# Rescheduling around the output projection: sample taps, tail copies, w_out residuals split between Pool and Vector, layer norm and swish interleaved by chunk, gate broadcasts moved to other PSUM banks

A Trainium2 kernel in raw Bass, reviewed for correctness before it was run.

## The reference

~~~python
import jax, jax.numpy as jnp
from jax import lax
import numpy as np
D_MODEL = 1024
BATCH = 1
SEQ = 1024
DEPTH = 1
DEC_BATCH = 8
DEC_SEQ = 8
PAST_LEN = 8192
PAGE_SIZE = 128
D_MIX = D_MODEL
W_A = D_MIX // 2
W_B = D_MIX - W_A
H_A = 8
H_B = 8
HD_B = W_B // H_B
D_IN = 2 * W_A + 2 * W_B
D_FF = 4 * D_MODEL
CONV_A_WIDTH = 31
CONV_B_WIDTH = 4
RG_C = 8.0
EPS = 1e-6
kernel_name = "hymba_conformer_rglru_adaln_decoder_step"
def rms_norm(x, g):
    xf = x.astype(jnp.float32)
    y = xf * lax.rsqrt(jnp.mean(xf * xf, axis=-1, keepdims=True) + EPS)
    return (y * g.astype(jnp.float32)).astype(x.dtype)
def layer_norm(x, g, b):
    xf = x.astype(jnp.float32)
    mu = jnp.mean(xf, axis=-1, keepdims=True)
    xc = xf - mu
    var = jnp.mean(xc * xc, axis=-1, keepdims=True)
    y = xc * lax.rsqrt(var + EPS) * g.astype(jnp.float32) + b.astype(jnp.float32)
    return y.astype(x.dtype)
def causal_dwconv(x, buf, w, b):
    k, c = w.shape
    xp = jnp.concatenate([buf.astype(x.dtype), x], axis=1)
    y = lax.conv_general_dilated(xp, w[:, None, :].astype(x.dtype), window_strides=(1,),
                                 padding='VALID', dimension_numbers=('NWC', 'WIO', 'NWC'),
                                 feature_group_count=c)
    return y + b, xp[:, xp.shape[1] - (k - 1):]
def rg_lru(x, h0, w_ga, b_ga, w_gx, b_gx, lam, reset_first):
    bsz, t, w = x.shape
    xh = x.reshape(bsz, t, H_B, HD_B)
    gate_a = jnp.einsum('bthi,hij->bthj', xh, w_ga).reshape(bsz, t, w) + b_ga
    gate_x = jnp.einsum('bthi,hij->bthj', xh, w_gx).reshape(bsz, t, w) + b_gx
    log_a = -RG_C * jax.nn.sigmoid(gate_a.astype(jnp.float32)) * jax.nn.softplus(-lam.astype(jnp.float32))
    a = jnp.exp(log_a)
    mult = jnp.sqrt(-jnp.expm1(2.0 * log_a))
    if reset_first:
        mult = mult.at[:, 0].set(1.0)
    bterm = mult * jax.nn.sigmoid(gate_x.astype(jnp.float32)) * x.astype(jnp.float32)
    if h0 is not None:
        bterm = bterm.at[:, 0].add(a[:, 0] * h0.astype(jnp.float32))
    def combine(l, r):
        a1, b1 = l
        a2, b2 = r
        return a1 * a2, a2 * b1 + b2
    _, h = lax.associative_scan(combine, (a, bterm), axis=1)
    return h.astype(x.dtype), h[:, -1].astype(x.dtype)
def trunk(x, c, bufs_a, bufs_b, hs, reset_first, w_ada, b_ada, g_mix, w_in, b_in,
          conv_a_w, conv_a_b, ln_a_g, ln_a_b, conv_b_w, conv_b_b,
          w_gate_a, b_gate_a, w_gate_x, b_gate_x, lru_lambda, w_out,
          g_ffn, w_up, w_down, g_final):
    new_a, new_b, new_h = [], [], []
    sc = jax.nn.silu(c)
    for l in range(DEPTH):
        mod = (jnp.einsum('bd,de->be', sc, w_ada[l]) + b_ada[l])[:, None, :]
        sh_m, sc_m, gt_m, sh_f, sc_f, gt_f = jnp.split(mod, 6, axis=-1)
        h = rms_norm(x, g_mix[l]) * (1 + sc_m) + sh_m
        u = jnp.einsum('btd,de->bte', h, w_in[l]) + b_in[l]
        u_val, u_glu, u_rec, u_y = jnp.split(u, [W_A, 2 * W_A, 2 * W_A + W_B], axis=-1)
        ga = u_val * jax.nn.sigmoid(u_glu)
        ca, nba = causal_dwconv(ga, bufs_a[l], conv_a_w[l], conv_a_b[l])
        ya = jax.nn.silu(layer_norm(ca, ln_a_g[l], ln_a_b[l]))
        cb, nbb = causal_dwconv(u_rec, bufs_b[l], conv_b_w[l], conv_b_b[l])
        hb, hlast = rg_lru(cb, None if hs is None else hs[l], w_gate_a[l], b_gate_a[l],
                           w_gate_x[l], b_gate_x[l], lru_lambda[l], reset_first)
        yb = hb * jax.nn.gelu(u_y)
        mix = jnp.einsum('bte,ed->btd', jnp.concatenate([ya, yb], axis=-1), w_out[l])
        x = x + gt_m * mix
        h2 = rms_norm(x, g_ffn[l]) * (1 + sc_f) + sh_f
        ff = jnp.square(jax.nn.relu(jnp.einsum('btd,df->btf', h2, w_up[l])))
        x = x + gt_f * jnp.einsum('btf,fd->btd', ff, w_down[l])
        new_a.append(nba)
        new_b.append(nbb)
        new_h.append(hlast)
    y = rms_norm(x, g_final)
    return y, jnp.stack(new_a), jnp.stack(new_b), jnp.stack(new_h)
def setup_inputs(seed: int = 0) -> dict:
    key = jax.random.key(seed)
    ks = jax.random.split(key, 40)
    f32 = jnp.float32
    def nrm(k, shape, scale):
        return jax.random.normal(k, shape, f32) * scale
    u = jax.random.uniform(ks[0], (DEPTH, W_B), f32, 0.9, 0.999)
    a_base = u ** (1.0 / RG_C)
    lru_lambda = jnp.log(a_base) - jnp.log1p(-a_base)
    return {
        "x_prompt": nrm(ks[1], (BATCH, SEQ, D_MODEL), 1.0),
        "x_sample": nrm(ks[2], (DEC_BATCH, DEC_SEQ, D_MODEL), 1.0),
        "c_prompt": nrm(ks[3], (BATCH, D_MODEL), 1.0),
        "c_sample": nrm(ks[4], (DEC_BATCH, D_MODEL), 1.0),
        "state_conv_a": nrm(ks[5], (DEPTH, DEC_BATCH, CONV_A_WIDTH - 1, W_A), 1.0),
        "state_conv_b": nrm(ks[6], (DEPTH, DEC_BATCH, CONV_B_WIDTH - 1, W_B), 1.0),
        "state_lru_h": nrm(ks[7], (DEPTH, DEC_BATCH, W_B), 0.5),
        "w_ada": nrm(ks[8], (DEPTH, D_MODEL, 6 * D_MODEL), D_MODEL ** -0.5),
        "b_ada": nrm(ks[9], (DEPTH, 6 * D_MODEL), 0.02),
        "g_mix": 1.0 + nrm(ks[10], (DEPTH, D_MODEL), 0.02),
        "w_in": nrm(ks[11], (DEPTH, D_MODEL, D_IN), D_MODEL ** -0.5),
        "b_in": nrm(ks[12], (DEPTH, D_IN), 0.02),
        "conv_a_w": nrm(ks[13], (DEPTH, CONV_A_WIDTH, W_A), CONV_A_WIDTH ** -0.5),
        "conv_a_b": nrm(ks[14], (DEPTH, W_A), 0.02),
        "ln_a_g": 1.0 + nrm(ks[15], (DEPTH, W_A), 0.02),
        "ln_a_b": nrm(ks[16], (DEPTH, W_A), 0.02),
        "conv_b_w": nrm(ks[17], (DEPTH, CONV_B_WIDTH, W_B), CONV_B_WIDTH ** -0.5),
        "conv_b_b": nrm(ks[18], (DEPTH, W_B), 0.02),
        "w_gate_a": nrm(ks[19], (DEPTH, H_B, HD_B, HD_B), HD_B ** -0.5),
        "b_gate_a": nrm(ks[20], (DEPTH, W_B), 0.02),
        "w_gate_x": nrm(ks[21], (DEPTH, H_B, HD_B, HD_B), HD_B ** -0.5),
        "b_gate_x": nrm(ks[22], (DEPTH, W_B), 0.02),
        "lru_lambda": lru_lambda,
        "w_out": nrm(ks[23], (DEPTH, D_MIX, D_MODEL), D_MIX ** -0.5),
        "g_ffn": 1.0 + nrm(ks[24], (DEPTH, D_MODEL), 0.02),
        "w_up": nrm(ks[25], (DEPTH, D_MODEL, D_FF), D_MODEL ** -0.5),
        "w_down": nrm(ks[26], (DEPTH, D_FF, D_MODEL), D_FF ** -0.5),
        "g_final": 1.0 + nrm(ks[27], (D_MODEL,), 0.02),
    }
def reference(x_prompt, x_sample, c_prompt, c_sample, state_conv_a, state_conv_b, state_lru_h,
              w_ada, b_ada, g_mix, w_in, b_in, conv_a_w, conv_a_b, ln_a_g, ln_a_b,
              conv_b_w, conv_b_b, w_gate_a, b_gate_a, w_gate_x, b_gate_x, lru_lambda,
              w_out, g_ffn, w_up, w_down, g_final):
    bp = x_prompt.shape[0]
    zeros_a = jnp.zeros((DEPTH, bp, CONV_A_WIDTH - 1, W_A), x_prompt.dtype)
    zeros_b = jnp.zeros((DEPTH, bp, CONV_B_WIDTH - 1, W_B), x_prompt.dtype)
    y_prompt, pa, pb, ph = trunk(
        x_prompt, c_prompt, zeros_a, zeros_b, None, True,
        w_ada, b_ada, g_mix, w_in, b_in, conv_a_w, conv_a_b, ln_a_g, ln_a_b,
        conv_b_w, conv_b_b, w_gate_a, b_gate_a, w_gate_x, b_gate_x, lru_lambda,
        w_out, g_ffn, w_up, w_down, g_final)
    y_sample, sa, sb, sh = trunk(
        x_sample, c_sample, state_conv_a, state_conv_b, state_lru_h, False,
        w_ada, b_ada, g_mix, w_in, b_in, conv_a_w, conv_a_b, ln_a_g, ln_a_b,
        conv_b_w, conv_b_b, w_gate_a, b_gate_a, w_gate_x, b_gate_x, lru_lambda,
        w_out, g_ffn, w_up, w_down, g_final)
    return (y_prompt, y_sample, pa, pb, ph, sa, sb, sh)
_drawn_inputs = setup_inputs
def setup_inputs(seed=0):
    import zlib
    import numpy as np
    out = dict(_drawn_inputs(seed))
    spreads = {}
    factors = {'g_mix': 2.956,
     'conv_a_b': 8.0,
     'ln_a_g': 22.406,
     'ln_a_b': 23.601,
     'b_gate_a': 8.0,
     'b_gate_x': 8.0,
     'g_ffn': 3.649,
     'g_final': 9.787}
    for name, (base, spread) in spreads.items():
        noise = np.random.default_rng([zlib.crc32(name.encode()), seed]).standard_normal(out[name].shape)
        drawn = base * np.exp(spread * noise) if base else spread * noise
        out[name] = __import__('jax').numpy.asarray(drawn.astype(out[name].dtype))
    for name, factor in factors.items():
        out[name] = (out[name] * factor).astype(out[name].dtype)
    return out
~~~

## The kernel before

This version passed the check below.

Parts that the change does not touch are left out, as marked.

~~~python
from contextlib import ExitStack
import concourse.bass as bass
from concourse import mybir
F32 = mybir.dt.float32
F32R = mybir.dt.float32r
ALU = mybir.AluOpType
ACT = mybir.ActivationFunctionType
AX = mybir.AxisListType
P = 128
D = 1024
KD = D // P
SEQ = 1024
NB, TB = 8, 8
SMP = NB * TB
TOK = SEQ + SMP
NT = SEQ // P + 1
WA = 512
J = WA // P
KA, KB = 31, 4
FF = 4096
FI = 4
NBLK = FF // (FI * P)
CH = 384
NC = 3
CW = [CH, CH, TOK - 2 * CH]
PROMPT2 = SEQ - 2 * CH
GA_P = KA - 1 + SEQ
GA_S = KA - 1 + TB
GA_W = GA_P + NB * GA_S
RB_P = KB - 1 + SEQ
RB_S = KB - 1 + TB
RB_W = RB_P + NB * RB_S
STEPS_A = KA + 2
EPS = 1e-6
N_ROWS_PAR = 15
C_BIN, C_BADA, C_GMIX, C_GFFN, C_CAB, C_LNG, C_LNB, C_CBB, C_BGA, C_BGX, C_LAM, C_CBW = (
    0, 16, 64, 72, 80, 84, 88, 92, 96, 100, 104, 108)
N_PAR = C_CBW + KB * J
M_SHM, M_SCM, M_GTM, M_SHF, M_SCF, M_GTF = (8 * i for i in range(6))
GW = 512
ADA0 = 4
ADA_G = 6 * D // GW
C_LO = 32
W_OUT0 = 16
W_MLP0 = W_OUT0 + KD
def trunk(nc, x_prompt, x_sample, c_prompt, c_sample, state_conv_a, state_conv_b, state_lru_h,
# ... lines 47 to 50 left out
    with ctx:
        def sb(name, shape, dt=F32):
            return ctx.enter_context(nc.sbuf_tensor(name, shape, dt))
        def shared(*layouts):
            out = {}
            for n, layout in enumerate(layouts):
                scope = ExitStack()
                for name, shape, dt in layout:
                    out[name] = scope.enter_context(nc.sbuf_tensor(name, shape, dt))
# ... lines 60 to 64 left out
        def sem(name):
            return ctx.enter_context(nc.semaphore(name))
# ... lines 67 to 117 left out
        ps = ctx.enter_context(nc.psum_tensor("ps", [P, 8, 512], F32))
# ... lines 119 to 182 left out
        def _(sp):
# ... lines 184 to 249 left out
            mlp(NBLK - 1, True)
            sp.wait_ge(hi_ready, W_MLP0 + 8 * NBLK)
            sp.wait_ge(lo_ready, W_MLP0 + 8 * NBLK)
            sp.dma_start(raw[:, 0, :], g_final.partition_broadcast(P)).then_inc(gf_in, 16)
            for t in range(NT):
                sp.wait_ge(fin_y, t + 1)
# ... lines 256 to 259 left out
        def _(pool):
# ... lines 261 to 265 left out
            pool.memset(eps[:, :], EPS).then_inc(pool_set, 1)
            pool.memset(ga[:, :, 0:KA - 1], 0.0).then_inc(ga_ready, 1)
            pool.memset(rec[:, :, 0:KB - 1], 0.0).then_inc(pool_set, 1)
            pool.memset(wg[:, :, :, :], 0.0).then_inc(pool_set, 1)
            def lo(n, slot, dst, hi):
                pool.wait_ge(hi_ready, n + 1)
                pool.tensor_tensor(dst, raw[:, slot, :], hi.bitcast(F32), ALU.subtract).then_inc(lo_ready, 1)
            def strip_lo(n, slot, used, count):
                wait(pool, used, count)
                lo(n, slot, w_lo[:, slot, :], w_hi[:, slot, :])
            def split_ada(q, slot):
                pool.wait_ge(ada_hi, q + 1)
                pool.tensor_tensor(aw_lo[:, slot, :], raw_ada[:, slot, :],
                                   aw_hi[:, slot, :].bitcast(F32), ALU.subtract).then_inc(ada_lo, 1)
            pool.wait_ge(ada0_used, 4 * ADA0)
            strip_lo(0, 0, strip_a, 0)
# ... lines 282 to 284 left out
            def product(j):
                pool.wait_ge(evac_b, NC * (j + 1))
                pool.wait_ge(evac_a, NC * (j + 1))
                pool.tensor_tensor(ga[:, j, KA - 1:GA_P], ga[:, j, KA - 1:GA_P], sg[:, 0:SEQ],
                                   ALU.mult).then_inc(ga_ready, 1)
                pool.tensor_tensor(ga_s[:, j, :, KA - 1:GA_S], ga_s[:, j, :, KA - 1:GA_S],
                                   sg[:, SEQ:TOK].rearrange("p (b t) -> p b t", t=TB),
                                   ALU.mult).then_inc(ga_ready, 1)
            def sample_taps(j, slot):
                pool.wait_ge(ga_ready, 2 * j + 3)
                wait(pool, smp_sum, j - 1)
                for t in range(TB):
                    last = pool.tensor_tensor(prod_v[:, slot, :, t, :], ga_s[:, j, :, t:t + KA],
                                              caw_j[:, bass.ds(j, 1), :].broadcast_to([P, NB, KA]), ALU.mult)
                last.then_inc(smp_ready, 1)
            def step(m, glu, first, last):
                if not last:
                    strip_lo(2 * m + 2, 0, strip_a, NC * (m + 1))
                split_ada(4 * m + 2, 0)
                split_ada(4 * m + 3, 1)
                if glu and first:
                    product(m)
                    pool.wait_ge(sa_cp, 2)
                    pool.wait_ge(tr_done, NT)
                    sample_taps(m, 0)
                if not last:
                    strip_lo(2 * m + 3, 1, strip_b, NC * (m + 1))
                    split_ada(4 * m + 4, 0)
                if glu and not first:
                    product(m)
                if not last:
                    split_ada(4 * m + 5, 1)
                if glu and not first:
                    sample_taps(m, m % 2)
            step(0, True, True, False)
            for m in range(1, J):
                step(m, True, False, False)
            pool.wait_ge(ga_ready, 2 * J + 1)
            for j in range(J):
                pool.tensor_copy(tail_a[:, j, :].rearrange("p (b s) -> p b s", b=NB), ga_s[:, j, :, TB:GA_S])
            pool.tensor_copy(tail_p[:, :, :], ga[:, :, SEQ:GA_P]).then_inc(tails, 1)
            with pool.Fori(J, 2 * J - 1) as m:
                step(m, False, False, False)
            step(2 * J - 1, False, False, True)
            pool.wait_ge(evac_a, 2 * J * NC)
            pool.wait_ge(evac_b, 2 * J * NC)
            for j in range(J):
                pool.tensor_copy(tail_b[:, j, :].rearrange("p (b s) -> p b s", b=NB), rec_s[:, j, :, TB:RB_S])
            pool.tensor_copy(tail_bp[:, :, :], rec[:, :, SEQ:RB_P]).then_inc(tails, 1)
            pool.wait_ge(st_tr, 5)
            pool.wait_ge(ada_evac, ADA_G)
            for g, row0 in ((0, M_GTM), (1, M_GTF)):
                for k in range(KD):
                    last = pool.tensor_copy(gt_tok[:, g, k, :].rearrange("p (b t) -> p b t", t=TB),
                                            mod[:, row0 + k, 1:9].unsqueeze(2).broadcast_to([P, NB, TB]))
            last.then_inc(tails, 1)
            pool.wait_ge(yb_done, J)
            pool.wait_ge(conva_tap, STEPS_A * J)
            for k in range(KD):
                lo(W_OUT0 + k, k % 2, wb_lo[:, k, :], wb_hi[:, k, :])
            lo(W_MLP0, 0, w_lo[:, 0, :], w_hi[:, 0, :])
            lo(W_MLP0 + 1, 1, w_lo[:, 1, :], w_hi[:, 1, :])
            def mlp(b, last):
                n = W_MLP0 + 2 + 8 * b
                pool.wait_ge(tile_done, NT * (b + 1))
                lo(n, 0, wb_lo[:, 0, :], wb_hi[:, 0, :])
                lo(n + 1, 1, wb_lo[:, 1, :], wb_hi[:, 1, :])
                strip_lo(n + 2, 0, up_done, 12 * b + 3)
                lo(n + 3, 1, wb_lo[:, 2, :], wb_hi[:, 2, :])
                lo(n + 4, 0, wb_lo[:, 3, :], wb_hi[:, 3, :])
                strip_lo(n + 5, 1, up_done, 12 * b + 6)
                if not last:
                    strip_lo(n + 6, 0, up_done, 12 * b + 9)
# ... lines 358 to 362 left out
        def _(act):
            ordered = [0]
            def own(ins):
                ordered[0] += 1
                ins.then_inc(act_ord, 1)
                act.wait_ge(act_ord, ordered[0])
            def load_rows(dst, src, s):
# ... lines 370 to 384 left out
            act.wait_ge(c_in, 32)
            act.activation(ld_c[:, 1, :], ld_c[:, 0, :], ACT.Sigmoid).then_inc(c_sig, 1)
            act.wait_ge(c_tr, 1)
            act.wait_ge(c_zero, 1)
            act.activation(stk[:, :, 0:9], ps[:, 0, 0:9 * KD].rearrange("p (k c) -> p k c", c=9), ACT.Copy).then_inc(c_cp, 1)
            def norm(n, t, src, junk, wait_free):
                wait_free()
# ... lines 392 to 395 left out
            def modulate(n, t, scale, shift0, slot, free):
                hf = xn[:, slot, :].rearrange("p (k c) -> p k c", c=P)
                if t < NT - 1:
                    act.wait_ge(tr_done, n + 1)
                    wait(act, nlo_done, free)
                    for k in range(4, KD):
                        last = act.activation(hf[:, k, :], ps[:, bank_pair(n) + 1, (k - 4) * P:(k - 3) * P],
# ... lines 403 to 406 left out
                act.wait_ge(hf_d, n + 1)
                act.activation(act_hi[:, :, t * P:t * P + rows[t]], hf[:, :, 0:rows[t]], ACT.Copy).then_inc(nhi_done, 1)
            def hi(n, slot, dst, loaded):
                act.wait_ge(raw_in[slot], loaded)
# ... lines 411 to 467 left out
            def chunk_out(c, src_bank, dst_p, dst_s, func, bias, done):
                if c < 2:
                    act.activation(dst_p(c * CH, CH), ps[:, src_bank, 0:CH], func, bias=bias).then_inc(done, 1)
                else:
                    act.activation(dst_p(c * CH, PROMPT2), ps[:, src_bank, 0:PROMPT2], func, bias=bias)
# ... lines 473 to 480 left out
            def rec_out(c, bank, j, done):
                chunk_out(c, bank, lambda o, w: rec[:, j, KB - 1 + o:KB - 1 + o + w], rec_s[:, j, :, KB - 1:RB_S],
                          ACT.Identity, par[:, bass.ds(C_BIN + 2 * J + j, 1)], done)
            def gelu_out(c, bank, j, done):
                chunk_out(c, bank, lambda o, w: gel[:, j, o:o + w],
                          gel[:, j, SEQ:TOK].rearrange("p (b t) -> p b t", t=TB), ACT.Gelu_apprx_tanh,
                          par[:, bass.ds(C_BIN + 3 * J + j, 1)], done)
            def step(m, first, last, out_a, out_b):
                if not first:
                    wait_apart(act, ada_used, 4 * m)
                    group_rows(m + ADA0 - 1, 6)
                for c in range(NC):
                    if c == 2 and not first:
                        wait_apart(act, ada_tr, m + ADA0)
                        group_out(m + ADA0 - 1, 7, 0)
                    wait_apart(act, strip_a, NC * m + c + 1)
                    out_a(c, 2 if first and c == 2 else c % 2)
                if not last:
                    act.wait_ge(raw_in[0], 16 * (m + 2))
                    act.activation(w_hi[:, 0, :], raw[:, 0, :], ACT.Copy).then_inc(hi_ready, 1)
                ada_split(m, 2)
                ada_split(m, 3)
                for c in range(NC):
                    wait_apart(act, strip_b, NC * m + c + 1)
                    out_b(c, (c + 1) % 2)
                if not last:
                    act.wait_ge(raw_in[1], 16 * (m + 2))
                    act.activation(w_hi[:, 1, :], raw[:, 1, :], ACT.Copy).then_inc(hi_ready, 1)
                if not last:
                    ada_split(m + 1, 0)
                    ada_split(m + 1, 1)
            def glu_step(j, first):
                def out_b(c, bank):
                    if c == 0:
                        act.wait_ge(ga_ready, 2 * j + 1)
                    gate_out(c, bank, j)
                step(j, first, False, lambda c, bank: value_out(c, bank, j), out_b)
            def rec_step(q):
                step(q + J, False, False, lambda c, bank: rec_out(c, bank, 2 * q, evac_a),
                     lambda c, bank: rec_out(c, bank, 2 * q + 1, evac_b))
            def gelu_step(q, last):
                step(q + J + J // 2, False, last, lambda c, bank: gelu_out(c, bank, 2 * q, evac_a),
                     lambda c, bank: gelu_out(c, bank, 2 * q + 1, evac_b))
            glu_step(0, True)
            with act.Fori(1, J) as j:
                glu_step(j, False)
            with act.Fori(0, J // 2) as q:
                rec_step(q)
            act.wait_ge(smp_sum, J)
            gelu_step(0, False)
            gelu_step(1, True)
            act.wait_ge(ada_used, 4 * 2 * J)
            group_rows(ADA_G - 1, 6)
            act.wait_ge(ada_tr, ADA_G)
            group_out(ADA_G - 1, 7, 0)
            act.wait_ge(k_done, 3 + 8)
            act.wait_ge(strip_b, NC * 2 * J)
            act.wait_ge(ada_used, 4 * 2 * J)
            def layer_norm(c):
                t0, w = c * CH, CW[c]
                act.wait_ge(xc_done, c + 1)
                if c == 0:
                    act.wait_ge(staged_out, 16 * 5)
                act.activation(sq[:, :, 0:w], conv_a[:, :, t0:t0 + w], ACT.Square).then_inc(sq_done, 1)
                act.wait_ge(var_done, c + 1)
                act.activation(rstd[:, t0:t0 + w], ps[:, 7, 0:w], ACT.Sqrt, bias=eps[:, :]).then_inc(sd_done, 1)
            def yb_hi(j):
                act.activation(act_hi[:, J + j, 0:SEQ], gel[:, j, 0:SEQ], ACT.Copy)
                act.activation(stk[:, J + j, 0:SMP], gel[:, j, SEQ:TOK], ACT.Copy).then_inc(yhi_done, 1)
            act.wait_ge(convb_tap, 2 * KB * J)
            act.wait_ge(tails, 2)
            for j in range(J):
                for c in range(NC):
                    act.wait_ge(gate_a, NC * j + c + 1)
                    act.activation(m_t[j][:, c * CH:c * CH + CW[c]], ps[:, c, 0:CW[c]], ACT.Tanh, scale=0.5,
                                   bias=hb[:, 0, j:j + 1]).then_inc(evac_a, 1)
                act.wait_ge(evac_a, NC * (2 * J + j + 1))
                act.activation(a_t[j], m_t[j], ACT.Exp, scale=k4[:, 1, j:j + 1], bias=k4[:, 1, j:j + 1]).then_inc(a_done, 1)
                act.wait_ge(a_done, j + 1)
                act.activation(m_t[j], m_t[j], ACT.Tanh, scale=k4[:, 0, j:j + 1], bias=k4[:, 0, j:j + 1]).then_inc(th_done, 1)
                wait(act, q_done, j)
                for c in range(NC):
                    act.wait_ge(gate_x, NC * j + c + 1)
# ... lines 564 to 568 left out
            def staged(n, dst, bank, r):
                act.wait_ge(st_tr, n + 1)
                act.activation(dst, ps[0:r, bank, :], ACT.Copy).then_inc(st_cp, 1)
                act.wait_ge(st_cp, n + 1)
            act.wait_ge(ada_lo, 4 * 2 * J)
            half_rows = 4 * (KA - 1)
            staged(0, stage[0:KA - 1, 2, :], 6, KA - 1)
            act.dma_start(ca_prompt[0, 0], stage[0:KA - 1, 2, :]).then_inc(staged_out, 16)
            for h in range(2):
                staged(1 + h, stage[0:half_rows, h, :], 7 - h, half_rows)
                act.dma_start(ca_sample[0, 4 * h:4 * h + 4].rearrange("b s c -> (b s) c"),
                              stage[0:half_rows, h, :]).then_inc(staged_out, 16)
            staged(3, stage[64:64 + KB - 1, 2, :], 7, KB - 1)
            act.dma_start(cb_prompt[0, 0], stage[64:64 + KB - 1, 2, :]).then_inc(staged_out, 16)
            staged(4, stage[32:32 + NB * (KB - 1), 2, :], 6, NB * (KB - 1))
            act.dma_start(cb_sample[0].rearrange("b s c -> (b s) c"),
                          stage[32:32 + NB * (KB - 1), 2, :]).then_inc(staged_out, 16)
            for c in range(NC):
                layer_norm(c)
            act.wait_ge(yb_done, J)
            for k in range(2):
                hi(W_OUT0 + k, k % 2, wb_hi[:, k, :], 16 * ((W_OUT0 + k) // 2 + 1))
            for j in range(J):
                yb_hi(j)
            act.wait_ge(st_tr, 6)
            act.activation(stage[0:9, 3, :], ps[0:9, 6, :], ACT.Copy).then_inc(st_cp, 1)
            act.wait_ge(st_cp, 6)
            act.dma_start(h_prompt[0], stage[0:1, 3, :]).then_inc(staged_out, 16)
            act.dma_start(h_sample[0], stage[1:9, 3, :]).then_inc(staged_out, 16)
            for k in range(2, 4):
                hi(W_OUT0 + k, k % 2, wb_hi[:, k, :], 16 * ((W_OUT0 + k) // 2 + 1))
            for c in range(NC):
                t0, w = c * CH, CW[c]
                act.wait_ge(xs_done, c + 1)
                wait(act, ya_done, c)
                act.activation(sq[:, :, 0:w], conv_a[:, :, t0:t0 + w], ACT.Sigmoid).then_inc(sig_done, 1)
                if c > 0:
                    hi(W_OUT0 + 2 + 2 * c, 0, wb_hi[:, 2 + 2 * c, :], 16 * ((W_OUT0 + 2 + 2 * c) // 2 + 1))
                    hi(W_OUT0 + 3 + 2 * c, 1, wb_hi[:, 3 + 2 * c, :], 16 * ((W_OUT0 + 3 + 2 * c) // 2 + 1))
                act.wait_ge(ya_done, c + 1)
                n = w if c < 2 else PROMPT2
                ins = act.activation(act_hi[:, 0:J, t0:t0 + n], conv_a[:, :, t0:t0 + n], ACT.Copy)
                if c == 2:
                    ins = act.activation(stk[:, 0:J, 0:SMP], conv_a[:, :, SEQ:TOK], ACT.Copy)
                ins.then_inc(yhi_done, 1)
            def gates_out(first, bank_p, bank_s):
                act.wait_ge(gt_mm, first + 1)
                act.activation(gt_p[:, :], ps[:, bank_p:bank_p + 2, :].rearrange("p a b -> p (a b)"), ACT.Copy).then_inc(gt_cp, 1)
                act.wait_ge(gt_mm, first + 2)
                act.activation(gt_s[:, :], ps[0:SMP, bank_s:bank_s + 2, :].rearrange("p a b -> p (a b)"), ACT.Copy).then_inc(gt_cp, 1)
            gates_out(0, 0, 2)
            strip_hi(W_MLP0, 0, strip_a, 0)
            strip_hi(W_MLP0 + 1, 1, strip_b, 0)
            act.wait_ge(staged_out, 16 * 7)
            act.wait_ge(sc_done, 2)
            for t in range(NT):
                n = NT + t
                if t > 0:
                    modulate(n - 1, t - 1, sc_f, M_SHF, 1, n - 1)
                def free():
                    act.wait_ge(rmw_done, t + 1)
                    act.wait_ge(tr_done, n)
                norm(n, t, x2, xn[:, 0, :], free)
            modulate(2 * NT - 1, NT - 1, sc_f, M_SHF, 1, 0)
            def mlp(b, last):
                n = W_MLP0 + 2 + 8 * b
                half = W_MLP0 // 2 + 1 + 4 * b
                def down(i, at, slot):
                    hi(n, slot, wb_hi[:, i, :], 16 * (half + at // 2 + 1))
                def strip(at, slot, count):
                    wait(act, up_done, count)
                    hi(n, slot, w_hi[:, slot, :], 16 * (half + at // 2 + 1))
                def relu_sq(i):
                    for c in range(NC):
                        q = 3 * i + c
                        r = relu[:, q % 2, 0:CW[c]]
                        act.wait_ge(up_done, 12 * b + q + 1)
                        wait(act, r2_done, 12 * b + q - 1)
                        act.activation(r, ps[:, 3 * (i % 2) + c, 0:CW[c]], ACT.Relu).then_inc(up_evac, 1)
                        act.wait_ge(up_evac, 12 * b + q + 1)
                        if c < 2:
                            act.activation(wb_hi[:, FI + i, c * CH:(c + 1) * CH], r, ACT.Square).then_inc(ffhi_done, 1)
                        else:
                            act.activation(wb_hi[:, FI + i, c * CH:SEQ], r[:, 0:PROMPT2], ACT.Square)
                            act.activation(stk[:, i, 0:SMP], r[:, PROMPT2:CW[c]], ACT.Square).then_inc(ffhi_done, 1)
                act.wait_ge(tile_done, NT * (b + 1))
                down(0, 0, 0)
# ... lines 656 to 681 left out
        def _(dve):
            ordered = [0]
            def own(ins):
                ordered[0] += 1
                ins.then_inc(dve_ord, 1)
                dve.wait_ge(dve_ord, ordered[0])
            dve.wait_ge(c_sig, 1)
# ... lines 689 to 715 left out
            def modulate(n, t, scale, shift0, slot, free):
# ... lines 717 to 740 left out
                dve.tensor_tensor(act_lo[:, :, cols], hf[:, :, 0:rows[t]], act_hi[:, :, cols].bitcast(F32),
                                  ALU.subtract).then_inc(nlo_done, 1)
            for g in range(ADA0):
                for i in range(4):
                    e = 4 * g + i
                    dve.wait_ge(ada0_hi, e + 1)
                    dve.tensor_tensor(w_lo[:, e % 2, :], ada0[:, g, 2 * i:2 * i + 2, :].rearrange("p a b -> p (a b)"),
                                      w_hi[:, e % 2, :].bitcast(F32), ALU.subtract).then_inc(ada0_lo, 1)
                if g < 3:
                    scale_rows(g, g, x2, x2[0:rows[g], g, :])
# ... lines 751 to 773 left out
            def conv(src, src_s, width, taps, out, j, done, bias_col, base):
                out_s = out[:, j, SEQ:TOK].rearrange("p (b t) -> p b t", t=TB)
                for k in range(width):
                    w = taps(k)
                    win, win_s = src[:, j, k:k + SEQ], src_s[:, j, :, k:k + TB]
                    if k == 0:
                        bias = par[:, bass.ds(bias_col + j, 1)]
                        dve.tensor_scalar(out[:, j, 0:SEQ], win, w, bias, ALU.mult, ALU.add).then_inc(done, 1)
                        dve.tensor_scalar(out_s, win_s, w, bias, ALU.mult, ALU.add).then_inc(done, 1)
                    else:
# ... lines 784 to 787 left out
                        dve.scalar_tensor_tensor(out=out_s, in0=win_s, scalar=w, in1=out_s,
                                                 op0=ALU.mult, op1=ALU.add).then_inc(done, 1)
            acc = [ps[:, 2 + 2 * n:4 + 2 * n, :].rearrange("p a b -> p (a b)") for n in range(2)]
            def conv_a_tile(j):
                out, out_s, bias = conv_a[:, j, 0:SEQ], conv_a[:, j, SEQ:TOK], par[:, bass.ds(C_CAB + j, 1)]
                for k in range(KA):
                    w, win, a = caw[:, bass.ds(j + k * J, 1)], ga[:, j, k:k + SEQ], acc[k % 2]
                    if k == 0:
                        dve.tensor_scalar(a, win, w, bias, ALU.mult, ALU.add).then_inc(conva_tap, 1)
                    elif k == 1:
                        dve.tensor_scalar(a, win, w, None, ALU.mult).then_inc(conva_tap, 1)
                    else:
                        if k == KA // 2:
                            dve.wait_ge(smp_ready, j + 1)
                            dve.tensor_reduce(out_s, smp_prod[:, j % 2, :, :], AX.X, ALU.add).then_inc(smp_sum, 1)
                        dve.wait_ge(conva_tap, STEPS_A * j + k - 1)
                        dve.scalar_tensor_tensor(out=out if k == KA - 1 else a, in0=win, scalar=w, in1=a,
                                                 op0=ALU.mult, op1=ALU.add).then_inc(conva_tap, 1)
                dve.wait_ge(conva_tap, STEPS_A * j + KA)
                dve.tensor_tensor(out, out, acc[1], ALU.add).then_inc(conva_tap, 1)
                dve.wait_ge(smp_sum, j + 1)
                dve.tensor_scalar(out_s, out_s, bias, None, ALU.add).then_inc(conva_tap, 1)
                dve.wait_ge(conva_tap, STEPS_A * (j + 1))
            dve.wait_ge(sa_cp, 2)
            with dve.Fori(0, J) as j:
# ... lines 813 to 822 left out
            for c in range(NC):
                t0, w = c * CH, CW[c]
                dve.wait_ge(mean_done, c + 1)
                dve.tensor_tensor(conv_a[:, :, t0:t0 + w], conv_a[:, :, t0:t0 + w], over_tiles(ps[:, 2 + c, 0:w], w),
                                  ALU.subtract).then_inc(xc_done, 1)
            def normalise(c):
                t0, w = c * CH, CW[c]
                dve.wait_ge(sd_done, c + 1)
# ... lines 831 to 833 left out
                for i in range(J):
                    last = dve.tensor_scalar(conv_a[:, i, t0:t0 + w], conv_a[:, i, t0:t0 + w],
                                             par[:, C_LNG + i:C_LNG + i + 1], par[:, C_LNB + i:C_LNB + i + 1],
                                             ALU.mult, ALU.add)
                last.then_inc(xs_done, 1)
            for j in range(J):
                dve.wait_ge(evac_b, NC * (2 * J + j + 1))
# ... lines 841 to 862 left out
            def swish(c):
                t0, w = c * CH, CW[c]
                dve.wait_ge(sig_done, c + 1)
                dve.tensor_tensor(conv_a[:, :, t0:t0 + w], conv_a[:, :, t0:t0 + w], sq[:, :, 0:w],
                                  ALU.mult).then_inc(ya_done, 1)
            def ya_lo(c):
                t0, w = c * CH, CW[c]
                dve.wait_ge(yhi_done, J + c + 1)
                n = w if c < 2 else PROMPT2
                ins = dve.tensor_tensor(act_lo[:, 0:J, t0:t0 + n], conv_a[:, :, t0:t0 + n],
                                        act_hi[:, 0:J, t0:t0 + n].bitcast(F32), ALU.subtract)
                if c == 2:
                    ins = dve.tensor_tensor(stk[:, 0:J, SMP:P], conv_a[:, :, SEQ:TOK],
                                            stk[:, 0:J, 0:SMP].bitcast(F32), ALU.subtract)
                ins.then_inc(ylo_done, 1)
            for c in range(NC):
                normalise(c)
            swish(0)
            for j in range(J):
                dve.wait_ge(yhi_done, j + 1)
                dve.tensor_tensor(act_lo[:, J + j, 0:SEQ], gel[:, j, 0:SEQ], act_hi[:, J + j, 0:SEQ].bitcast(F32),
                                  ALU.subtract)
                dve.tensor_tensor(stk[:, J + j, SMP:P], gel[:, j, SEQ:TOK], stk[:, J + j, 0:SMP].bitcast(F32),
                                  ALU.subtract).then_inc(ylo_done, 1)
            ya_lo(0)
            for c in range(1, NC):
                swish(c)
                ya_lo(c)
            dve.wait_ge(ada_evac, ADA_G)
            scales(sc_f, M_SCF, C_GFFN)
            def add_tile(t, bank, first):
                src = ps[:, bank:bank + 2, :].rearrange("p a b -> p (a b)")
                if t < NT - 1:
                    dve.tensor_tensor(src, src, gt_p[:, :], ALU.mult).then_inc(gated, 1)
                    dve.wait_ge(gated, first + 1)
                    dve.tensor_tensor(x2[:, t, :], x2[:, t, :], src, ALU.add).then_inc(rmw_done, 1)
                else:
                    dve.tensor_tensor(src[0:SMP], src[0:SMP], gt_s[:, :], ALU.mult).then_inc(gated, 1)
                    dve.tensor_tensor(src[SMP:P], src[SMP:P], gt_s[:, :], ALU.mult).then_inc(gated, 1)
                    dve.wait_ge(gated, first + 2)
                    dve.tensor_tensor(x2[0:SMP, t, :], x2[0:SMP, t, :], src[0:SMP], ALU.add).then_inc(gated, 1)
                    dve.wait_ge(gated, first + 3)
                    dve.tensor_tensor(x2[0:SMP, t, :], x2[0:SMP, t, :], src[SMP:P], ALU.add).then_inc(rmw_done, 1)
            GATED = NT - 1 + 3
            dve.wait_ge(gt_cp, 2)
            dve.wait_ge(sc_done, 2)
            for t in range(NT):
# ... lines 910 to 918 left out
            def squares(b):
                for q in range(12):
# ... lines 921 to 930 left out
                    if c == 2:
                        ins = dve.tensor_tensor(stk[:, i, SMP:P], f[:, PROMPT2:CW[c]], stk[:, i, 0:SMP].bitcast(F32),
                                                ALU.subtract)
                    ins.then_inc(fflo_done, 1)
            def mlp(b, last):
                squares(b)
                if last:
                    dve.wait_ge(gf_in, 16)
                if isinstance(b, int) and b == 0:
                    dve.wait_ge(gt_cp, 4)
                for t in range(NT):
                    dve.wait_ge(tile_done, NT * (b + 1) + t + 1)
# ... lines 943 to 947 left out
            def final(t):
# ... lines 949 to 951 left out
                dve.scalar_tensor_tensor(out=x2[0:r, t, :], in0=x2[0:r, t, :], scalar=ssq[0:r, 2, t:t + 1],
                                         in1=raw[0:r, 0, :], op0=ALU.mult, op1=ALU.mult).then_inc(fin_y, 1)
            mlp(0, False)
            with dve.Fori(1, NBLK - 1) as b:
# ... lines 956 to 958 left out
        def _(pe):
# ... lines 960 to 1086 left out
            def turn_state(n, bank, r, src):
                wait(pe, st_cp, n - 1)
                for j in range(J):
                    last = nc.tensor.transpose(ps[0:r, bank, j * P:(j + 1) * P], src(j), ident[:, :])
# ... lines 1091 to 1094 left out
            for h in range(2):
                turn_state(1 + h, 7 - h, 4 * (KA - 1), lambda j: tail_a[:, j, 120 * h:120 * h + 120])
            pe.wait_ge(evac_a, 2 * J * NC)
            pe.wait_ge(evac_b, 2 * J * NC)
            pe.wait_ge(tails, 2)
# ... lines 1100 to 1107 left out
            last.then_inc(st_tr, 1)
            def gates(row0, bank_p, bank_s):
                for k in range(KD):
                    g = mod[:, row0 + k, :]
                    last = mm(ps[:, bank_p + k // 4, (k % 4) * P:(k % 4 + 1) * P], g[:, 0:1].broadcast_to([P, P]),
                              ident[:, :], start=True, stop=True)
                last.then_inc(gt_mm, 1)
                for k in range(KD):
                    last = mm(ps[0:SMP, bank_s + k // 4, (k % 4) * P:(k % 4 + 1) * P],
                              gt_tok[:, int(row0 == M_GTF), k, :], ident[:, :],
                              start=True, stop=True)
                last.then_inc(gt_mm, 1)
            pe.wait_ge(evac_a, 3 * J * NC)
            pe.wait_ge(evac_b, 3 * J * NC)
            pe.wait_ge(ya_done, NC)
            pe.wait_ge(tails, 3)
            gates(M_GTM, 0, 2)
            def tile_product(t, bank, n_k, act_k, ready):
                for k in range(n_k):
                    ready(k)
                    halves = [(ps[:, bank + h, :], wb_hi[:, k, h * 512:(h + 1) * 512],
                               wb_lo[:, k, h * 512:(h + 1) * 512]) for h in range(2)]
                    end = k == n_k - 1
                    if t < NT - 1:
                        ah, al = act_k(k)
                        for out, wh, wl in halves:
                            mm(out, ah, wh, start=(k == 0), stop=False)
                            mm(out, ah, wl, start=False, stop=False)
                        for out, wh, wl in halves:
                            last = mm(out, al, wh, start=False, stop=end)
                    else:
                        for out, wh, wl in halves:
                            mm(out, stk[:, k, :], wh, start=(k == 0), stop=False)
                            last = mm(out, stk[:, k, :], wl, start=False, stop=end)
                last.then_inc(tile_done, 1)
            pe.wait_ge(gt_cp, 2)
            pe.wait_ge(yhi_done, J + NC)
            pe.wait_ge(ylo_done, J + NC)
            def w_out_ready(k):
                pe.wait_ge(hi_ready, W_OUT0 + k + 1)
                pe.wait_ge(lo_ready, W_OUT0 + k + 1)
            for t in range(NT):
                wait(pe, rmw_done, t - 1)
                tile_product(t, 0 if t % 2 == 0 else 2, KD,
                             lambda k: (act_hi[:, k, t * P:(t + 1) * P], act_lo[:, k, t * P:(t + 1) * P]),
                             w_out_ready if t == 0 else lambda k: None)
                if t > 0:
                    if t == 1:
                        pe.wait_ge(st_cp, 6)
                    turn(NT + t - 1, t - 1, xn[:, 0, :])
            def mlp(b, first):
                n = W_MLP0 + 8 * b
                for i in range(FI):
                    at = (0, 1, 4, 7)[i]
                    pe.wait_ge(hi_ready, n + at + 1)
                    pe.wait_ge(lo_ready, n + at + 1)
                    if i == 1:
                        pe.wait_ge(rmw_done, NT * b + NT - 1)
                    for c in range(NC):
                        if first and i == 0:
                            if c == 0:
# ... lines 1169 to 1172 left out
                            pe.wait_ge(nlo_done, NT + min(3 * c + 3, NT))
                        wait(pe, up_evac, 12 * b + 3 * i + c - 5)
                        strip(i % 2, 3 * (i % 2) + c, c, up_done)
                if first:
                    pe.wait_ge(up_evac, 12)
                    gates(M_GTF, 6, 4)
                    pe.wait_ge(gt_cp, 4)
                for t in range(NT):
                    pe.wait_ge(rmw_done, NT * (b + 1) + max(t - 1, 0))
                    if t == 1:
                        pe.wait_ge(up_evac, 12 * b + 12)
                    def ready(k):
                        if t == 0:
                            pe.wait_ge(hi_ready, n + (3, 4, 6, 7)[k])
                            pe.wait_ge(lo_ready, n + (3, 4, 6, 7)[k])
                        if t % NC == 0:
                            pe.wait_ge(ffhi_done, 12 * b + 3 * k + t // NC + 1)
# ... lines 1190 to 1198 left out
_INS = ["x_prompt", "x_sample", "c_prompt", "c_sample", "state_conv_a", "state_conv_b", "state_lru_h",
# ... lines 1200 to 1202 left out
_OUTS = [(1, SEQ, D), (NB, TB, D), (1, 1, KA - 1, WA), (1, 1, KB - 1, WA), (1, 1, WA),
         (1, NB, KA - 1, WA), (1, NB, KB - 1, WA), (1, NB, WA)]
def kernel(**inputs):
# ... lines 1206 to 1210 left out
    for name in _INS:
        a = _np.ascontiguousarray(inputs[name])
        arrays[f"in_{name}"] = a
        args.append(nc.dram_tensor(f"in_{name}", a.shape, mybir.dt.from_np(a.dtype), kind="ExternalInput").ap())
    for i, shape in enumerate(_OUTS):
        args.append(nc.dram_tensor(f"out_{i}", shape, F32, kind="ExternalOutput").ap())
# ... lines 1217 to 1220 left out
~~~

## The change

The change takes stalls out of the stretch from the input projection to the output projection. Pool issues its weight residuals ahead of the sample taps and runs one more projection step before the tail copies. Vector takes the odd w_out residuals, and Scalar and Vector interleave layer norm, swish and the w_out splits chunk by chunk. The gate broadcasts go to banks 4 to 7, so the output projection can start on banks 0 to 3 before the later chunks of activations are split.

~~~diff
--- before.py
+++ after.py
@@ -305,26 +305,26 @@
                 if glu and first:
                     product(m)
                     pool.wait_ge(sa_cp, 2)
                     pool.wait_ge(tr_done, NT)
-                    sample_taps(m, 0)
                 if not last:
                     strip_lo(2 * m + 3, 1, strip_b, NC * (m + 1))
                     split_ada(4 * m + 4, 0)
                 if glu and not first:
                     product(m)
                 if not last:
                     split_ada(4 * m + 5, 1)
-                if glu and not first:
+                if glu:
                     sample_taps(m, m % 2)
             step(0, True, True, False)
             for m in range(1, J):
                 step(m, True, False, False)
+            step(J, False, False, False)
             pool.wait_ge(ga_ready, 2 * J + 1)
             for j in range(J):
                 pool.tensor_copy(tail_a[:, j, :].rearrange("p (b s) -> p b s", b=NB), ga_s[:, j, :, TB:GA_S])
             pool.tensor_copy(tail_p[:, :, :], ga[:, :, SEQ:GA_P]).then_inc(tails, 1)
-            with pool.Fori(J, 2 * J - 1) as m:
+            with pool.Fori(J + 1, 2 * J - 1) as m:
                 step(m, False, False, False)
             step(2 * J - 1, False, False, True)
             pool.wait_ge(evac_a, 2 * J * NC)
             pool.wait_ge(evac_b, 2 * J * NC)
@@ -339,10 +339,12 @@
                                             mod[:, row0 + k, 1:9].unsqueeze(2).broadcast_to([P, NB, TB]))
             last.then_inc(tails, 1)
             pool.wait_ge(yb_done, J)
             pool.wait_ge(conva_tap, STEPS_A * J)
-            for k in range(KD):
+            for k in range(0, KD, 2):
+                pool.wait_ge(lo_ready, W_OUT0 + k)
                 lo(W_OUT0 + k, k % 2, wb_lo[:, k, :], wb_hi[:, k, :])
+            pool.wait_ge(lo_ready, W_OUT0 + KD)
             lo(W_MLP0, 0, w_lo[:, 0, :], w_hi[:, 0, :])
             lo(W_MLP0 + 1, 1, w_lo[:, 1, :], w_hi[:, 1, :])
             def mlp(b, last):
                 n = W_MLP0 + 2 + 8 * b
@@ -518,16 +520,19 @@
             def rec_step(q):
                 step(q + J, False, False, lambda c, bank: rec_out(c, bank, 2 * q, evac_a),
                      lambda c, bank: rec_out(c, bank, 2 * q + 1, evac_b))
             def gelu_step(q, last):
-                step(q + J + J // 2, False, last, lambda c, bank: gelu_out(c, bank, 2 * q, evac_a),
+                def out_a(c, bank):
+                    if q == 0 and c == 0:
+                        act.wait_ge(smp_sum, J)
+                    gelu_out(c, bank, 2 * q, evac_a)
+                step(q + J + J // 2, False, last, out_a,
                      lambda c, bank: gelu_out(c, bank, 2 * q + 1, evac_b))
             glu_step(0, True)
             with act.Fori(1, J) as j:
                 glu_step(j, False)
             with act.Fori(0, J // 2) as q:
                 rec_step(q)
-            act.wait_ge(smp_sum, J)
             gelu_step(0, False)
             gelu_step(1, True)
             act.wait_ge(ada_used, 4 * 2 * J)
             group_rows(ADA_G - 1, 6)
@@ -582,48 +587,57 @@
             act.dma_start(cb_prompt[0, 0], stage[64:64 + KB - 1, 2, :]).then_inc(staged_out, 16)
             staged(4, stage[32:32 + NB * (KB - 1), 2, :], 6, NB * (KB - 1))
             act.dma_start(cb_sample[0].rearrange("b s c -> (b s) c"),
                           stage[32:32 + NB * (KB - 1), 2, :]).then_inc(staged_out, 16)
-            for c in range(NC):
-                layer_norm(c)
+            def w_out_hi(k):
+                hi(W_OUT0 + k, k % 2, wb_hi[:, k, :], 16 * ((W_OUT0 + k) // 2 + 1))
+            def swish_gate(c):
+                t0, w = c * CH, CW[c]
+                act.wait_ge(xs_done, c + 1)
+                wait(act, ya_done, c)
+                act.activation(sq[:, :, 0:w], conv_a[:, :, t0:t0 + w], ACT.Sigmoid).then_inc(sig_done, 1)
+            def ya_hi(c):
+                act.wait_ge(ya_done, c + 1)
+                t0, n = c * CH, CW[c] if c < 2 else PROMPT2
+                ins = act.activation(act_hi[:, 0:J, t0:t0 + n], conv_a[:, :, t0:t0 + n], ACT.Copy)
+                if c == 2:
+                    ins = act.activation(stk[:, 0:J, 0:SMP], conv_a[:, :, SEQ:TOK], ACT.Copy)
+                ins.then_inc(yhi_done, 1)
+            layer_norm(0)
+            layer_norm(1)
             act.wait_ge(yb_done, J)
-            for k in range(2):
-                hi(W_OUT0 + k, k % 2, wb_hi[:, k, :], 16 * ((W_OUT0 + k) // 2 + 1))
+            w_out_hi(0)
+            w_out_hi(1)
+            layer_norm(2)
+            swish_gate(0)
             for j in range(J):
                 yb_hi(j)
+            ya_hi(0)
             act.wait_ge(st_tr, 6)
             act.activation(stage[0:9, 3, :], ps[0:9, 6, :], ACT.Copy).then_inc(st_cp, 1)
             act.wait_ge(st_cp, 6)
             act.dma_start(h_prompt[0], stage[0:1, 3, :]).then_inc(staged_out, 16)
             act.dma_start(h_sample[0], stage[1:9, 3, :]).then_inc(staged_out, 16)
-            for k in range(2, 4):
-                hi(W_OUT0 + k, k % 2, wb_hi[:, k, :], 16 * ((W_OUT0 + k) // 2 + 1))
-            for c in range(NC):
-                t0, w = c * CH, CW[c]
-                act.wait_ge(xs_done, c + 1)
-                wait(act, ya_done, c)
-                act.activation(sq[:, :, 0:w], conv_a[:, :, t0:t0 + w], ACT.Sigmoid).then_inc(sig_done, 1)
-                if c > 0:
-                    hi(W_OUT0 + 2 + 2 * c, 0, wb_hi[:, 2 + 2 * c, :], 16 * ((W_OUT0 + 2 + 2 * c) // 2 + 1))
-                    hi(W_OUT0 + 3 + 2 * c, 1, wb_hi[:, 3 + 2 * c, :], 16 * ((W_OUT0 + 3 + 2 * c) // 2 + 1))
-                act.wait_ge(ya_done, c + 1)
-                n = w if c < 2 else PROMPT2
-                ins = act.activation(act_hi[:, 0:J, t0:t0 + n], conv_a[:, :, t0:t0 + n], ACT.Copy)
-                if c == 2:
-                    ins = act.activation(stk[:, 0:J, 0:SMP], conv_a[:, :, SEQ:TOK], ACT.Copy)
-                ins.then_inc(yhi_done, 1)
+            for c in range(1, NC):
+                w_out_hi(2 * c)
+                w_out_hi(2 * c + 1)
+                swish_gate(c)
+                ya_hi(c)
+            w_out_hi(6)
+            w_out_hi(7)
             def gates_out(first, bank_p, bank_s):
                 act.wait_ge(gt_mm, first + 1)
                 act.activation(gt_p[:, :], ps[:, bank_p:bank_p + 2, :].rearrange("p a b -> p (a b)"), ACT.Copy).then_inc(gt_cp, 1)
                 act.wait_ge(gt_mm, first + 2)
                 act.activation(gt_s[:, :], ps[0:SMP, bank_s:bank_s + 2, :].rearrange("p a b -> p (a b)"), ACT.Copy).then_inc(gt_cp, 1)
-            gates_out(0, 0, 2)
-            strip_hi(W_MLP0, 0, strip_a, 0)
-            strip_hi(W_MLP0 + 1, 1, strip_b, 0)
+            gates_out(0, 4, 6)
             act.wait_ge(staged_out, 16 * 7)
             act.wait_ge(sc_done, 2)
             for t in range(NT):
                 n = NT + t
+                if t == 3:
+                    strip_hi(W_MLP0, 0, strip_a, 0)
+                    strip_hi(W_MLP0 + 1, 1, strip_b, 0)
                 if t > 0:
                     modulate(n - 1, t - 1, sc_f, M_SHF, 1, n - 1)
                 def free():
                     act.wait_ge(rmw_done, t + 1)
@@ -796,9 +810,9 @@
                         dve.tensor_scalar(a, win, w, bias, ALU.mult, ALU.add).then_inc(conva_tap, 1)
                     elif k == 1:
                         dve.tensor_scalar(a, win, w, None, ALU.mult).then_inc(conva_tap, 1)
                     else:
-                        if k == KA // 2:
+                        if k == KA // 4:
                             dve.wait_ge(smp_ready, j + 1)
                             dve.tensor_reduce(out_s, smp_prod[:, j % 2, :, :], AX.X, ALU.add).then_inc(smp_sum, 1)
                         dve.wait_ge(conva_tap, STEPS_A * j + k - 1)
                         dve.scalar_tensor_tensor(out=out if k == KA - 1 else a, in0=win, scalar=w, in1=a,
@@ -874,21 +888,30 @@
                 if c == 2:
                     ins = dve.tensor_tensor(stk[:, 0:J, SMP:P], conv_a[:, :, SEQ:TOK],
                                             stk[:, 0:J, 0:SMP].bitcast(F32), ALU.subtract)
                 ins.then_inc(ylo_done, 1)
-            for c in range(NC):
-                normalise(c)
+            def w_out_lo(k):
+                dve.wait_ge(hi_ready, W_OUT0 + k + 1)
+                dve.wait_ge(lo_ready, W_OUT0 + k)
+                dve.tensor_tensor(wb_lo[:, k, :], raw[:, k % 2, :], wb_hi[:, k, :].bitcast(F32),
+                                  ALU.subtract).then_inc(lo_ready, 1)
+            normalise(0)
+            normalise(1)
+            w_out_lo(1)
             swish(0)
             for j in range(J):
                 dve.wait_ge(yhi_done, j + 1)
                 dve.tensor_tensor(act_lo[:, J + j, 0:SEQ], gel[:, j, 0:SEQ], act_hi[:, J + j, 0:SEQ].bitcast(F32),
                                   ALU.subtract)
                 dve.tensor_tensor(stk[:, J + j, SMP:P], gel[:, j, SEQ:TOK], stk[:, J + j, 0:SMP].bitcast(F32),
                                   ALU.subtract).then_inc(ylo_done, 1)
             ya_lo(0)
+            normalise(2)
             for c in range(1, NC):
+                w_out_lo(2 * c + 1)
                 swish(c)
                 ya_lo(c)
+            w_out_lo(7)
             dve.wait_ge(ada_evac, ADA_G)
             scales(sc_f, M_SCF, C_GFFN)
             def add_tile(t, bank, first):
                 src = ps[:, bank:bank + 2, :].rearrange("p a b -> p (a b)")
@@ -1118,11 +1141,12 @@
                               start=True, stop=True)
                 last.then_inc(gt_mm, 1)
             pe.wait_ge(evac_a, 3 * J * NC)
             pe.wait_ge(evac_b, 3 * J * NC)
-            pe.wait_ge(ya_done, NC)
+            pe.wait_ge(xs_done, NC)
+            pe.wait_ge(st_cp, 6)
             pe.wait_ge(tails, 3)
-            gates(M_GTM, 0, 2)
+            gates(M_GTM, 4, 6)
             def tile_product(t, bank, n_k, act_k, ready):
                 for k in range(n_k):
                     ready(k)
                     halves = [(ps[:, bank + h, :], wb_hi[:, k, h * 512:(h + 1) * 512],
@@ -1139,22 +1163,25 @@
                         for out, wh, wl in halves:
                             mm(out, stk[:, k, :], wh, start=(k == 0), stop=False)
                             last = mm(out, stk[:, k, :], wl, start=False, stop=end)
                 last.then_inc(tile_done, 1)
-            pe.wait_ge(gt_cp, 2)
-            pe.wait_ge(yhi_done, J + NC)
-            pe.wait_ge(ylo_done, J + NC)
             def w_out_ready(k):
                 pe.wait_ge(hi_ready, W_OUT0 + k + 1)
                 pe.wait_ge(lo_ready, W_OUT0 + k + 1)
             for t in range(NT):
                 wait(pe, rmw_done, t - 1)
+                if t % NC == 0:
+                    pe.wait_ge(yhi_done, J + t // NC + 1)
+                    pe.wait_ge(ylo_done, J + t // NC + 1)
+                elif t == NT - 1:
+                    pe.wait_ge(yhi_done, J + NC)
+                    pe.wait_ge(ylo_done, J + NC)
                 tile_product(t, 0 if t % 2 == 0 else 2, KD,
                              lambda k: (act_hi[:, k, t * P:(t + 1) * P], act_lo[:, k, t * P:(t + 1) * P]),
                              w_out_ready if t == 0 else lambda k: None)
                 if t > 0:
                     if t == 1:
-                        pe.wait_ge(st_cp, 6)
+                        pe.wait_ge(gt_cp, 2)
                     turn(NT + t - 1, t - 1, xn[:, 0, :])
             def mlp(b, first):
                 n = W_MLP0 + 8 * b
                 for i in range(FI):
~~~

## The check

The check is the build for the chip, then a run in the instruction-level simulator with its race detector on. The run must end, and the outputs must be finite and agree with the reference within bounds. The ways it can end:

A. it passes
B. a data race: two accesses to the same memory (SBUF, PSUM or DRAM) that nothing orders, a PSUM bank conflict among them
C. a semaphore race: a wait that different increments can meet, or an increment or clear that is not ordered with a wait and can change what the wait sees
D. deadlock or hang: instructions wait on each other for ever, whether the build finds the cycle, the simulator stops, or the run times out
E. NaN or inf turns up in an output or on the way
F. wrong values: finite, but they differ from the reference by more than the check allows
G. a read of memory that was never written or still holds another tile's data, or an access out of bounds
H. the build refuses the kernel: no space, an operand or instruction that the hardware rules do not allow, or a check of the builder such as low-precision accumulation
I. the chip stops the program with an error

## The review, before the run

**`lo_ready`, now incremented by two engines.** Pool's main loop still yields 16: two at the start, then two per step for m = 0..6 (0, 1–3, the unrolled 4, `Fori(5, 7)`), with step 7 last.
- For even k, Pool waits `lo_ready, W_OUT0 + k` and raises the count to 17, 19, 21, 23.
- For odd k, Vector waits `lo_ready, W_OUT0 + k` and raises it to 18, 20, 22, 24.
- Pool waits for 24 before `lo(W_MLP0...)`. The increments are totally ordered, so each count names one producer.
- Vector's writes to `wb_lo` inherit Pool's `yb_done` and `conva_tap` waits through count 17.

**Deadlock around `raw`.** The refill of a slot should need the residual two strips back.
- `w_out_hi(3)` needs count 18, from `w_out_lo(1)`, which precedes `swish(0)`.
- `w_out_hi(5)` needs 20, from `w_out_lo(3)`, which precedes `swish(1)`.
- `w_out_hi(7)` needs 22, from `w_out_lo(5)`, which precedes `swish(2)`.
- Vector's `hi_ready` waits (18, 20, 22, 24) are met by Scalar before Scalar needs the following swish, or after `ya_hi(2)` for the last. No cycle.
- `strip_hi` at t == 3 needs count 24 at most. Vector reaches that before its first `add_tile`.

**Layer norm and swish.** `sq` is rewritten by `swish_gate(0)` only after `layer_norm(2)` has waited `var_done` 3. Later chunks wait `ya_done, c`. `normalise(2)` needs `sd_done` 3, which Scalar produces before it waits on any swish. `xs_done` still counts chunks in order.

**PSUM banks.** `gates(M_GTM, 4, 6)` follows these waits:
- `evac_a` and `evac_b` at 3·J·NC, for the recurrent gate products;
- `xs_done` 3, which implies `sd_done` 3, so the variance in bank 7 has been read;
- `st_cp` 6, so the state transpose in bank 6 has been read.

Banks 0 to 3 are free for `tile_product` under the same waits. The first `turn` into the upper banks waits `gt_cp` 2. Scalar's gate copy (4–7) and PE's projection (0–3) use different banks.

**Projection by chunk.** `yhi_done` and `ylo_done` count four yb tiles, then three chunks. Tiles 0, 3 and 6 wait for 5, 6 and 7, matching 384 columns per chunk. Tile 8 asks for 7. Writes to later chunks touch other columns than the tile being read.

**Sample taps.** Product j brings `ga_ready` to 2j+3. The two `smp_prod` slots are protected by `smp_sum, j - 1`. Reducing at tap 7 makes Vector wait for Pool earlier. Pool's path to `sample_taps(0)` passes through Scalar and PE, not through that tap. `smp_sum` J still precedes the first write of `gel`, because the wait sits at q == 0, c == 0.

**Gate staging.** `gt_p` and `gt_s` are written after Scalar's own `ya_done` 3 wait and in its program order after the w_out splits, so moving PE's wait from `ya_done` to `xs_done` loses nothing there.

**Least trusted places.**
1. The tail copies now run after step J. Before, they preceded `strip_lo(10)`, hence PE's step 5 and the last `rec` output. Now they precede `strip_lo(12)`, hence PE's step 6. If the conv-b output shared bytes with `ga` and relied on that indirect order, a race would appear. No shown line says they share, and Scalar and PE wait on `tails` before the later phases.
2. `ya_hi(0)` and `ya_lo(0)` now precede the `st_tr` 6 wait. If the recurrent state lived in `act_hi` or `act_lo`, its last columns would be 1023 and beyond in an aligned row. The early writes cover columns 0–383, and chunks 1 and 2 still follow `st_tr` 6.

**Numerics and legality.** The residual arithmetic is the same subtraction moved to Vector, with both SBUF inputs on the same partitions. Shapes and dtypes are unchanged. No new unwritten reads: `gates` fills all 512 columns of each bank that is copied.

Chances: A 79, B 8, C 3, D 4, E 1, F 2, G 1, H 1, I 1.

Forecast: A

## The result

The version passed the check.

## Which parts matter

Each of these was run through the same check:

- the change without its part at lines 529 to 613 (from `act.wait_ge(smp_sum, J)`) of the kernel before: passed the check
- the change without its part at lines 878 to 1124 (from `for c in range(NC):`) of the kernel before: deadlocked ("DeadlockException: Deadlock detected! / simulate(): machine quiescent with 12 timeline(s) still parked — deadlock: /   core 0 I-1601: parked on SemWait { wait: SyncWait { sync_type: semaphore, id: 119, ant_name: Some("raw_in1"), wait_mode: sem_ge_imm, wait_value: Some(160), wait_reg: None }, receive_overhead_ns: 8 }")
- the change without its part at lines 1143 to 1156 (from `pe.wait_ge(gt_cp, 2)`) of the kernel before: passed the check

## Why

**Two engines raise `lo_ready`.** Before the change Pool alone raised it.

- Pool's step loop leaves the count at 16. It then runs the even strips, each behind `pool.wait_ge(lo_ready, W_OUT0 + k)`.
- Vector runs the odd strips, each behind `dve.wait_ge(lo_ready, W_OUT0 + k)`.
- So 17, 19, 21 and 23 come from Pool, and 18, 20, 22 and 24 from Vector. One increment is enabled at a time.
- Pool's `pool.wait_ge(lo_ready, W_OUT0 + KD)` hands the chain back before the MLP strips.
- Without these waits, a count could be met by either engine's increment, and a consumer could take one strip's residual for another's (not run).

**The halves belong together.** One run shows one side of this: with lines 878 to 1124 left out, which hold Vector's share, it deadlocked. Vector's share without Pool's was not run.

- In that hybrid, Scalar still issues `w_out_hi(1)` early and `w_out_hi(3)` in the trip c = 1 of its swish loop.
- Pool issues the residual for k = 0, raising the count to 17, and for k = 2 waits for 18.
- Vector has no `w_out_lo(1)`, so nothing produces 18.
- The parked wait is `raw_in1` at 160. For k = 3, `16 * ((W_OUT0 + k) // 2 + 1)` is 160, and no other shown wait on that semaphore has that value.
- So Scalar appears to wait for the slot's reload, which waits for a residual that nobody computes. SP's load code is left out, so that last link is inferred.

**Vector's place in the chain.** `w_out_lo(1)`, `(3)` and `(5)` precede `swish(0)`, `(1)` and `(2)`. They need `w_out_hi` of the same k, which Scalar issues before it needs that swish, and Pool's residual for k - 1, which needs `w_out_hi(k - 1)` and the count before it. Putting `w_out_lo(3)` after `swish(2)` would close a cycle: `swish(2)` needs `swish_gate(2)`, which follows Scalar's `w_out_hi(5)`, and that needs count 20 (inferred from the same reload rule, not run).

**Gates in banks 4 to 7.** PE waits `xs_done` 3 and `st_cp` 6.

- `xs_done` 3 follows `sd_done` 3, so Scalar has read the variance in bank 7.
- `sd_done` 3 follows `xc_done` 3, so Vector has read the third mean, `ps[:, 2 + c, 0:w]`, in bank 4.
- `st_cp` 6 covers the state rows in bank 6.
- `gates(M_GTM, 4, 6)` and `gates_out(0, 4, 6)` must name the same banks. The deadlocking hybrid had them differ, but it stopped on `raw_in1`, so it tests nothing here.

**Projection by chunk.** Four yb tiles and then three chunks give 5, 6 and 7, which are the values that tiles 0, 3 and 6 wait for. Tile 8 reads `stk` and asks for 7. Banks 0 to 3 no longer hold gates, so the `gt_cp` wait can move to the first `turn`. The run with lines 1143 to 1156 restored also passed, so the older, coarser waits pass the check too.

**Scalar's order.** With lines 529 to 613 restored, the check passed. Vector's new order works with either Scalar order.

**Not settled.** No run isolates the Pool reordering, the tap moved to `KA // 4`, or the tail copies after `step(J, ...)`. Buffer sharing sits in left-out lines. That those parts are safe rests on the full pass and the shown waits.

## On a chip

The Trainium skill's page "PSUM — Partial Sum Buffer" says that two engines on one bank and quadrant at once raise an error on silicon, so the bank separation between the gate copies and the projection would also have to hold under real timing; the code keeps the two on different banks and makes PE wait `gt_cp` 2 before its first `turn`, and no chip run is shown. Whether the new schedule is faster is also not shown.

## The review in hindsight

The forecast was right. The deciding step was numbering the `lo_ready` increments one by one: Pool gives 17, 19, 21, 23 and Vector gives 18, 20, 22, 24. The review then checked that `w_out_lo(1)`, `(3)` and `(5)` each stand before the swish that Scalar needs next. The deadlocking hybrid fits that chain: taking Vector's share away parks a wait on `raw_in1` at 160, the value for k = 3. It also fits the review's stated assumption that "The refill of a slot should need the residual two strips back", made without SP's lines.

There is one real gap. The bank argument for `gates(M_GTM, 4, 6)` lists the gate products, the variance in bank 7 and the state transpose in bank 6. It leaves out the mean of chunk 2, which Vector reads from bank 4 through `ps[:, 2 + c, 0:w]` with c = 2, and the conv accumulators in banks 4 and 5. The same `xs_done` wait covers the mean, since `layer_norm(2)` waits `xc_done` 3 before it raises `sd_done` 3, and the accumulators come earlier in Vector's order, behind its `conva_tap` waits. The conclusion stands.

The two least-trusted places were fairly marked as depending on buffer sharing in left-out lines; the full pass found no race there.

## What to carry to other kernels

When work on one semaphore is split between two engines, number every increment and check that each count waited for can be met by one set of increments only; here, on `lo_ready`, each engine waits for the count just before its own when the other engine raised it. Apply such a split on all engines together: the run that kept one engine's half and dropped the other's deadlocked on a wait for a load that, as far as the shown lines tell, could never be issued. When PSUM users move to other banks, list every earlier reader and writer of each new bank and find the wait that covers it. Part runs show which pieces are separable; two of the three here were.
